# A change to a kernel

A Trainium2 kernel in Tile. Each change is traced through the code before it is run; then its result is given, and at the end why.

## The inputs

From the reference program:

~~~python
D_MODEL = 1024
BATCH = 1
SEQ = 2048
DEPTH = 1
DEC_BATCH = 8
DEC_SEQ = 1
PAST_LEN = 16384
PAGE_SIZE = 128
D_MIX = D_MODEL
D_S5 = D_MIX // 2
S5_CH = 16
S5_GROUPS = D_S5 // S5_CH
S5_STATE = 64
D_POOL = D_MIX - D_S5
POOL_WINDOWS = (2, 4, 8, 16)
N_POOL = len(POOL_WINDOWS)
POOL_CH = D_POOL // N_POOL
POOL_BUF = max(POOL_WINDOWS) - 1
D_FF = ((8 * D_MODEL // 3 + 127) // 128) * 128
CONV_W = 3
EPS = 1e-6
DT_MIN = 1e-3
DT_MAX = 1e-1
kernel_name = "hymba_s5_pool_convffn_step"
_drawn_inputs = setup_inputs
def setup_inputs(seed: int = 0) -> dict:
    key = jax.random.key(seed)
    ks = jax.random.split(key, 32)
    f32 = jnp.float32
    nrm = lambda k, s, sc: jax.random.normal(k, s, f32) * sc
    n_idx = jnp.arange(S5_STATE, dtype=f32)
    return {
        "x_prompt": nrm(ks[0], (BATCH, SEQ, D_MODEL), 1.0),
        "x_sample": nrm(ks[1], (DEC_BATCH, DEC_SEQ, D_MODEL), 1.0),
        "state_s5_re": nrm(ks[2], (DEPTH, DEC_BATCH, S5_GROUPS, S5_STATE), 0.3),
        "state_s5_im": nrm(ks[3], (DEPTH, DEC_BATCH, S5_GROUPS, S5_STATE), 0.3),
        "state_pool": nrm(ks[4], (DEPTH, DEC_BATCH, POOL_BUF, D_POOL), 1.0),
        "state_ffn_conv": nrm(ks[5], (DEPTH, DEC_BATCH, CONV_W - 1, 2 * D_FF), 1.0),
        "norm_mix_g": 1.0 + nrm(ks[6], (DEPTH, D_MODEL), 0.02),
        "w_in": nrm(ks[7], (DEPTH, D_MODEL, D_MIX), D_MODEL ** -0.5),
        "s5_a_re": -0.5 + nrm(ks[8], (DEPTH, S5_GROUPS, S5_STATE), 0.01),
        "s5_a_im": math.pi * n_idx + nrm(ks[9], (DEPTH, S5_GROUPS, S5_STATE), 0.01),
        "s5_log_dt": jax.random.uniform(ks[10], (DEPTH, S5_GROUPS), f32,
                                         math.log(DT_MIN), math.log(DT_MAX)),
        "s5_b_re": nrm(ks[11], (DEPTH, S5_GROUPS, S5_STATE, S5_CH), (2 * S5_CH) ** -0.5),
        "s5_b_im": nrm(ks[12], (DEPTH, S5_GROUPS, S5_STATE, S5_CH), (2 * S5_CH) ** -0.5),
        "s5_c_re": nrm(ks[13], (DEPTH, S5_GROUPS, S5_CH, S5_STATE), (2 * S5_STATE) ** -0.5),
        "s5_c_im": nrm(ks[14], (DEPTH, S5_GROUPS, S5_CH, S5_STATE), (2 * S5_STATE) ** -0.5),
        "s5_d": nrm(ks[15], (DEPTH, D_S5), 1.0),
        "s5_w_glu": nrm(ks[16], (DEPTH, D_S5, D_S5), D_S5 ** -0.5),
        "pool_w": nrm(ks[17], (DEPTH, N_POOL, POOL_CH, POOL_CH), POOL_CH ** -0.5),
        "pool_scale": 1.0 + nrm(ks[18], (DEPTH, D_POOL), 0.02),
        "w_out": nrm(ks[19], (DEPTH, D_MIX, D_MODEL), D_MIX ** -0.5),
        "norm_ffn_g": 1.0 + nrm(ks[20], (DEPTH, D_MODEL), 0.02),
        "ffn_w_up": nrm(ks[21], (DEPTH, D_MODEL, 2 * D_FF), D_MODEL ** -0.5),
        "ffn_conv_w": nrm(ks[22], (DEPTH, CONV_W, 2 * D_FF), CONV_W ** -0.5),
        "ffn_conv_b": nrm(ks[23], (DEPTH, 2 * D_FF), 0.02),
        "ffn_w_down": nrm(ks[24], (DEPTH, D_FF, D_MODEL), D_FF ** -0.5),
        "norm_final_g": 1.0 + nrm(ks[25], (D_MODEL,), 0.02),
    }
def setup_inputs(seed=0):
    import zlib
    import numpy as np
    out = dict(_drawn_inputs(seed))
    spreads = {}
    factors = {'norm_mix_g': 2.707,
     's5_a_re': 52.978,
     'pool_scale': 5.183,
     'norm_ffn_g': 9.559,
     'ffn_conv_b': 13.408,
     'norm_final_g': 21.176,
     's5_c_re': 6.534,
     's5_c_im': 6.32}
    for name, (base, spread) in spreads.items():
        noise = np.random.default_rng([zlib.crc32(name.encode()), seed]).standard_normal(out[name].shape)
        drawn = base * np.exp(spread * noise) if base else spread * noise
        out[name] = __import__('jax').numpy.asarray(drawn.astype(out[name].dtype))
    for name, factor in factors.items():
        out[name] = (out[name] * factor).astype(out[name].dtype)
    return out
~~~

## The kernel

This version passes the check below. Parts that the changes do not touch are left out, as marked.

~~~python
from contextlib import ExitStack
import numpy as np
import concourse.bacc as bacc
import concourse.bass as bass
import concourse.tile as tile
from concourse import mybir
from concourse.bass_utils import run_bass_kernel_spmd
F32 = mybir.dt.float32
F32R = mybir.dt.float32r
I32 = mybir.dt.int32
AF = mybir.ActivationFunctionType
ALU = mybir.AluOpType
AX = mybir.AxisListType
PSUM = bass.MemoryType.PSUM
DRAM = bass.MemoryType.DRAM
D = 1024
# ... lines 17 to 19 left out
G = 32
# ... lines 21 to 23 left out
HJ = NJ // 2
O_11, O_21, O_22, O_T1, O_T2, O_T3, O_T4 = range(7)
EPS = 1e-6
KT = D // 128
SUBS = [(0, 512), (512, 512), (1024, 512), (1536, 264), (1800, 256)]
HALVES = [[0, 1], [2, 3, 4]]
CSUBS = [(256 * i, 256) for i in range(6)] + [(1536, 264), (1800, 256)]
PARTS = [[0, 1], [2, 3], [4, 5], [6], [7]]
CW = 264
PLO = ()
UNITS = [(0, 256, 256), (512, 256, 256), (1024, 256, 256), (1536, 264, 256)]
WINDOWS = (2, 4, 8, 16)
C_G1, C_G2, C_GF, C_PS, C_CW, C_CB, C_N = 0, 8, 16, 24, 28, 28 + 132, 28 + 132 + 44
P_BX, P_BXS, P_CL, P_CLS, P_N = 96, 96 + 512, 96 + 1024, 96 + 1536, 96 + 2048
# ... lines 38 to 44 stand in the diff
    es = ExitStack()
    with es:
        dram = es.enter_context(tc.tile_pool(name="dram", bufs=1, space=DRAM))
        u_d = [[dram.tile([128, 8, 128], F32, name=f"u_d{m}_{h}") for h in range(2)] for m in range(4)]
        us_d = [dram.tile([128, NS], F32, name=f"us_d{m}") for m in range(4)]
        y_d = [[dram.tile([8, 128, 128], F32, name=f"y_d{m}_{h}") for h in range(2)] for m in range(4)]
        ys_d = [dram.tile([128, NS], F32, name=f"ys_d{m}") for m in range(4)]
        z_d = [dram.tile([4, 128, n], F32, name=f"z_d{i}") for i, (_, n) in enumerate(CSUBS)]
        x1_d = [dram.tile([KT, 128, n], F32, name=f"x1_d{i}") for i, (_, n) in enumerate(CSUBS)]
        xn_d = [dram.tile([KT, 128, n], F32, name=f"xn_d{i}") for i, (_, n) in enumerate(CSUBS)]
        op_d = [dram.tile([7, HJ, 128, n], F32, name=f"op_d{i}") for i, (_, n, _) in enumerate(UNITS)]
        x2_d = [dram.tile([4, 128, n], F32, name=f"x2_d{i}") for i, (_, n) in enumerate(CSUBS)]
        ops_d = [dram.tile([128, 4, OPW], F32, name=f"ops_d{q}") for q in range(8)]
        tab_d = [dram.tile([128, 2, 4, 128], F32, name=f"tab_d{q}") for q in range(8)]
        const = es.enter_context(tc.tile_pool(name="const", bufs=1))
        ones = const.tile([128, 128], F32, name="ones")
        P.memset(ones, 1.0)
        cst = const.tile([128, C_N], F32, name="cst")
        def col(c0, i):
            return cst[:, c0 + i:c0 + i + 1]
        ep = ExitStack()
        psA = ep.enter_context(tc.tile_pool(name="psA", bufs=3, space=PSUM))
        def split(hi, lo, src, eng=None):
            S.copy(out=hi, in_=src)
            (eng or V).tensor_tensor(out=lo, in0=src, in1=hi.bitcast(F32), op=ALU.subtract)
        def split_scaled(hi, lo, src, g):
            S.activation(out=hi, in_=src, func=AF.Copy, scale=g)
            V.scalar_tensor_tensor(out=lo, in0=src, scalar=g, in1=hi.bitcast(F32), op0=ALU.mult, op1=ALU.subtract)
        def mm3(ps, w, r):
            K = len(r)
            for k in range(K):
                wh, wl = w(k)
                rh, rl = r[k]
                T.matmul(ps, lhsT=wh, rhs=rh, start=k == 0, stop=False)
                T.matmul(ps, lhsT=wh, rhs=rl, start=False, stop=False)
                T.matmul(ps, lhsT=wl, rhs=rh, start=False, stop=k == K - 1)
        def load_w(pool, src, kk, tag, eng=None, bufs=None):
            raw = pool.tile([128, kk, 128], F32, tag=tag + "r", name=tag + "r")
            Y.dma_start(out=raw, in_=src)
            hi = pool.tile([128, kk, 128], F32R, tag=tag + "h", name=tag + "h", bufs=bufs)
            lo = pool.tile([128, kk, 128], F32R, tag=tag + "l", name=tag + "l", bufs=bufs)
            split(hi, lo, raw, eng)
# ... lines 87 to 92 stand in the diff
            v = misc.tile([128, 8], F32, tag="rs_v", name="rs_v")
            s = misc.tile([128, 8], F32, tag="rs_s", name="rs_s")
            r = misc.tile([128, 8], F32, tag="rs_r", name="rs_r")
            v, s, r = v[:, :nb], s[:, :nb], r[:, :nb]
            V.tensor_scalar(out=v, in0=ssum, scalar1=1.0 / D, scalar2=EPS, op0=ALU.mult, op1=ALU.add)
            S.activation(out=s, in_=v, func=AF.Sqrt)
            V.reciprocal(out=r, in_=s)
            V.tensor_tensor(out=s, in0=r, in1=r, op=ALU.mult)
            V.tensor_tensor(out=s, in0=s, in1=v, op=ALU.mult)
# ... lines 102 to 110 left out
        def rstd_from(acc, out, n):
            nb = (n + 127) // 128
            ps = psm[0].tile([128, 512], F32, tag="ms", name="ps_st")
            if n % 128:
                V.memset(ps[:, 0:nb], 1.0)
            for b in range(nb):
                w = min(128, n - b * 128)
                T.matmul(ps[0:w, b:b + 1], lhsT=acc[:, b * 128:b * 128 + w], rhs=ones[:, 0:1], start=True, stop=True)
            rstd_bcast(ps[:, 0:nb], out, n)
        def y_load(ce, i):
            t0, n = CSUBS[i]
            last = i == len(CSUBS) - 1
            npt = n - NS if last else n
            half = t0 // 1024
            c0, ncn = (t0 - half * 1024) // 8, npt // 8
            out = []
            for m in range(4):
                yr = ce.tile([128, CW], F32, tag=f"yr{m}", name="yr")
                yh, yl = (ce.tile([128, CW], F32R, tag=f"y{x}{m}", name=f"y{x}") for x in "hl")
                Y.dma_start(out=yr[:, 0:npt].rearrange("p (t c) -> p t c", t=8),
                            in_=y_d[m][half][:, :, c0:c0 + ncn].rearrange("t p c -> p t c"))
                def nat(t):
                    return t[:, 0:npt].rearrange("p (c t) -> p c t", t=8)
                yv = yr[:, 0:npt].rearrange("p (t c) -> p c t", t=8)
                split(nat(yh), nat(yl), yv)
                if last:
                    Y.dma_start(out=yr[:, npt:n], in_=ys_d[m])
                    split(yh[:, npt:n], yl[:, npt:n], yr[:, npt:n])
                out.append((yh[:, :n], yl[:, :n], yr, yv))
            return out
        el = ExitStack()
        cA = el.enter_context(tc.tile_pool(name="cA", bufs=1))
        sp = el.enter_context(tc.tile_pool(name="sp", bufs=1, reuse_waits="tile"))
        epw = ExitStack()
        psW = epw.enter_context(tc.tile_pool(name="psW", bufs=1, space=PSUM, side="right"))
        ec = es.enter_context(ExitStack())
        with ExitStack() as er_:
            xp = er_.enter_context(tc.tile_pool(name="xp", bufs=2, side="right"))
            wp = er_.enter_context(tc.tile_pool(name="wp", bufs=2, side="right"))
            exa = ExitStack()
            xpa = exa.enter_context(tc.tile_pool(name="xpa", bufs=1))
            epar = ExitStack()
            par = epar.enter_context(tc.tile_pool(name="par", bufs=1))
# ... lines 154 to 158 left out
            def prep_x(i):
                t0, n = SUBS[i]
                tiles = []
                acc = xp.tile([128, 512], F32, tag="acc", name="acc", bufs=1)
                for k in range(KT):
# ... lines 164 to 168 left out
                    Y.dma_start(out=raw[:, :n], in_=a["xT"][k, :, t0:t0 + n])
                    if i < 4:
                        pool = xp if i % 2 else xpa
                        hi = pool.tile([128, 520], F32R, tag=f"xh{k}", name="xh", bufs=1)
                        lo = pool.tile([128, 520], F32R, tag=f"xl{k}", name="xl", bufs=1)
                        pair[k] = (hi, lo)
                    else:
                        hi, lo = (t[:, SUBS[3][1]:] for t in pair[k])
                    split_scaled(hi[:, :n], lo[:, :n], raw[:, :n], col(C_G1, k))
                    tiles.append((hi[:, :n], lo[:, :n]))
                    if k == 0:
                        S.activation(out=acc[:, :n], in_=raw[:, :n], func=AF.Square)
                    else:
                        sq = xp.tile([128, 512], F32, tag="sq", name="sq")
                        S.activation(out=sq[:, :n], in_=raw[:, :n], func=AF.Square)
                        P.tensor_tensor(out=acc[:, :n], in0=acc[:, :n], in1=sq[:, :n], op=ALU.add)
# ... lines 185 to 191 left out
                rstd_from(acc[:, :n], rs[:, :n], n)
                rst[i] = rs
            Y.dma_start(out=cst, in_=a["cst"])
            wts[0] = load_w(wp, a["w_in"][0], KT, "w")
# ... lines 196 to 206 left out
            def s5_params(par, tmp):
                prm = tmp.tile([128, P_CL], F32, name="prm")
# ... lines 209 to 217 left out
                def new(ring=False):
                    if ring:
                        return tmp.tile([128, 32], F32, name="qr", tag="qr", bufs=4)
                    cnt[0] += 1
                    return tmp.tile([128, 32], F32, name=f"q{cnt[0]}", tag=f"q{cnt[0]}")
# ... lines 223 to 243 left out
                def exp(x):
# ... lines 245 to 247 left out
                    r = stt(k, 2.12194440054690583e-4, r)
                    p = poly(r, [1 / 5040., 1 / 720., 1 / 120., 1 / 24., 1 / 6., 0.5, 1.0, 1.0])
                    e = ts(k, 127.0, 8388608.0, ALU.add, ALU.mult, ring=True)
                    ei = tmp.tile([128, 32], I32, name="ei")
                    V.tensor_copy(out=ei, in_=e)
                    return tt(p, ei.bitcast(F32), ALU.mult)
                dt = exp(ld)
                er = exp(tt(dt, ar, ALU.mult))
                PH = tmp.tile([128, 9, G], F32, name="PH")
                V.tensor_tensor(out=PH[:, 0, :], in0=dt, in1=ai, op=ALU.mult)
# ... lines 258 to 264 stand in the diff
                    V.tensor_scalar(out=o, in0=x, scalar1=m, scalar2=b, op0=op0, op1=op1)
                def st9(o, x, m, y, op0=ALU.mult, op1=ALU.add):
                    V.scalar_tensor_tensor(out=o, in0=x, scalar=m, in1=y, op0=op0, op1=op1)
                def rnd9(o, x, m):
                    ts9(o, x, m, 12582912.0)
                    ts9(o, o, 1.0, -12582912.0)
                def poly9(o, x, cs):
                    ts9(o, x, cs[0], cs[1])
                    for c_ in cs[2:]:
                        V.tensor_tensor(out=o, in0=o, in1=x, op=ALU.mult)
                        ts9(o, o, 1.0, c_)
                rnd9(k9, PH, 0.6366197723675814)
                st9(r9, k9, -1.5703125, PH)
                st9(r9, k9, -4.837512969970703125e-4, r9)
                st9(r9, k9, -7.54978995489188216e-8, r9)
                rnd9(q9, k9, 0.25)
                st9(q9, q9, -4.0, k9)
                V.tensor_tensor(out=a9, in0=r9, in1=r9, op=ALU.mult)
                poly9(c9, a9, [1 / 40320., -1 / 720., 1 / 24., -0.5, 1.0])
                poly9(s9, a9, [1 / 362880., -1 / 5040., 1 / 120., -1 / 6., 1.0])
                V.tensor_tensor(out=s9, in0=s9, in1=r9, op=ALU.mult)
                V.tensor_tensor(out=a9, in0=q9, in1=q9, op=ALU.mult)
                ts9(o9, a9, 1.0, None, ALU.is_equal, ALU.bypass)
                ts9(a9, a9, 4.0, None, ALU.is_equal, ALU.bypass)
                V.tensor_tensor(out=r9, in0=s9, in1=c9, op=ALU.subtract)
                V.tensor_tensor(out=r9, in0=r9, in1=o9, op=ALU.mult)
                V.tensor_tensor(out=c9, in0=c9, in1=r9, op=ALU.add)
                V.tensor_tensor(out=s9, in0=s9, in1=r9, op=ALU.subtract)
                st9(b9, q9, 1.0, a9, ALU.is_equal, ALU.add)
                ts9(b9, b9, -2.0, 1.0)
                V.tensor_tensor(out=c9, in0=c9, in1=b9, op=ALU.mult)
                st9(b9, q9, -1.0, a9, ALU.is_equal, ALU.add)
                ts9(b9, b9, -2.0, 1.0)
                V.tensor_tensor(out=s9, in0=s9, in1=b9, op=ALU.mult)
                c, s = c9[:, 0, :], s9[:, 0, :]
                V.tensor_scalar(out=q9, in0=s9, scalar1=sg, scalar2=None, op0=ALU.mult)
# ... lines 301 to 304 left out
                ta0 = tmp.tile([128, 2, G, 4], F32, name="ta0")
# ... lines 306 to 316 left out
                t4 = tmp.tile([128, 4, G], F32, name="t4")
                def cm(o, n, x):
# ... lines 319 to 321 left out
                    V.tensor_tensor(out=t4[:, :n], in0=xi_, in1=yi, op=ALU.mult)
                    V.tensor_tensor(out=PR[:, o:o + n, :], in0=xr_, in1=yr, op=ALU.mult)
                    V.tensor_tensor(out=PR[:, o:o + n, :], in0=PR[:, o:o + n, :], in1=t4[:, :n], op=ALU.subtract)
                    V.tensor_tensor(out=t4[:, :n], in0=xi_, in1=yr, op=ALU.mult)
                    V.tensor_tensor(out=PI[:, o:o + n, :], in0=xr_, in1=yi, op=ALU.mult)
                    V.tensor_tensor(out=PI[:, o:o + n, :], in0=PI[:, o:o + n, :], in1=t4[:, :n], op=ALU.add)
# ... lines 328 to 355 left out
                tb = tmp.tile([128, G, CH], F32, name="tb")
# ... lines 357 to 368 left out
            def s5_build(qd):
# ... lines 370 to 373 left out
                ops = sp.tile([128, 4, OPW], F32, tag="ops", name="ops", bufs=2)
# ... lines 375 to 384 left out
                Z = ops[:, :, 256:400].rearrange("p g (t h) -> p g t h", h=CH)
# ... lines 386 to 388 left out
                P.memset(ops[:, :, 128:256], 0.0)
# ... lines 390 to 393 left out
                S.copy(out=ops[:, :, 0:128], in_=ps)
                pk = psm[0].tile([128, 4, 128], F32, tag="ms", name="ps_kt")
                for i in range(4):
                    T.matmul(pk[0:16, i, :], lhsT=q["BX"][:, g0 + i, :], rhs=ops[:, i, 256:384], start=True, stop=True)
# ... lines 398 to 402 left out
                for s in range(8):
                    Y.dma_start(out=ops[s:128:8, :, 128 + s * 16:256], in_=kt[:, :, 0:128 - s * 16])
                Y.dma_start(out=ops_d[qd], in_=ops)
# ... lines 406 to 411 left out
                lds[0, qd] = [None, ops, tab]
# ... lines 413 to 417 left out
            def s5_load(half, qd):
                m, r0 = qd // 2, (qd % 2) * 64
                U = sp.tile([128, 4, 144], F32, tag="U", name="U", bufs=2)
# ... lines 421 to 430 left out
                ops = sp.tile([128, 4, OPW], F32, tag="ops", name="opsl", bufs=2)
                Y.dma_start(out=ops, in_=ops_d[qd])
                tab = sp.tile([128, 2, 4, 128], F32, tag="tab", name="tabl", bufs=2)
                Y.dma_start(out=tab, in_=tab_d[qd])
                lds[half, qd] = [U, ops, tab]
            def v4(x):
                return x.rearrange("p (b j) c -> p b j c", j=2)
            def s5_scan(half, qd):
                U, ops, tab = lds[half, qd]
# ... lines 440 to 450 left out
                for i in range(4):
                    T.matmul(w[:, i // 2, (i % 2) * 136:(i % 2) * 136 + n], lhsT=ops[:, i, 0:128], rhs=U[:, i, 8:8 + n],
# ... lines 453 to 476 left out
                H = sp.tile([128, 4, 137], F32, tag="H", name="H", bufs=2)
# ... lines 478 to 484 left out
                lds[half, qd].append(H)
            def s5_out(half, qd):
                U, ops, tab, H = lds.pop((half, qd))
# ... lines 488 to 492 left out
                for i in range(4):
                    yo = yps[:, i // 2, (i % 2) * 136:(i % 2) * 136 + n]
                    T.matmul(yo, lhsT=ops[:, i, 128:256], rhs=U[:, i, o:136], start=True, stop=False)
                    T.matmul(yo, lhsT=ops[:, i, 272:400], rhs=H[:, i, o:136], start=False, stop=True)
# ... lines 497 to 506 left out
            def pool_path(i, m, ps):
                t0, n = SUBS[i]
# ... lines 509 to 548 left out
            def pool_z(i, m, pl):
                t0, n = SUBS[i]
# ... lines 551 to 553 left out
                S.activation(out=zt[:, :n], in_=pz[:, :n], func=AF.Copy, scale=col(C_PS, m))
                o = 0
                for c in PARTS[i]:
                    w = CSUBS[c][1]
# ... lines 558 to 562 left out
            def unit(half, m, i, wt):
                t0, n = SUBS[i]
                x = len(spare)
                if 3 <= x < 7:
                    if x % 2:
                        spare.append(psW.tile([128, 2, 512], F32, tag="W" if x == 3 else "Yp", name="ps_sp"))
                    else:
                        spare.append(spare[-1])
                    ps = spare[-1][:, (x + 1) % 2, :]
                else:
                    spare.append(None)
                    ps = psA.tile([128, 512], F32, tag="mm", name="ps_in")
                mm3(ps[:, :n], wt, xr[i])
                if m >= 4:
                    pl = pool_path(i, m - 4, ps)
                    later.append(lambda: pool_z(i, m - 4, pl))
# ... lines 579 to 584 left out
                c0 = (t0 - half * 1024) // 8
# ... lines 586 to 598 left out
            def units(half, ms, subs=None, k=1):
                for m in ms:
                    if m not in wts:
                        wts[m] = load_w(wp, a["w_in"][m], KT, "w", P if half else V)
                for i in subs or HALVES[half]:
                    for m in ms:
# ... lines 605 to 608 left out
                        for _ in range(k):
                            back()
                if subs is None or subs[-1] == HALVES[half][-1]:
# ... lines 612 to 614 left out
            def back():
                if bg:
                    p = tc.cur_priority
                    tc.cur_priority = p + BGO
                    bg.pop(0)()
                    tc.cur_priority = p
            def s5_queue(half):
                out = []
                for q in range(10):
                    if q < 8:
                        out.append(lambda q=q: s5_load(half, q))
                    if 1 <= q < 9:
                        out.append(lambda q=q - 1: s5_scan(half, q))
                    if 2 <= q:
                        out.append(lambda q=q - 2: s5_out(half, q))
                return out
            wts[1] = load_w(wp, a["w_in"][1], KT, "w")
# ... lines 632 to 634 left out
            with tc.tile_pool(name="tmp", bufs=1) as tmp:
                s5_params(par, tmp)
            units(0, (2,))
            vp = er_.enter_context(tc.tile_pool(name="vp", bufs=1, side="right"))
            for q in range(10):
                if q < 8:
                    bg.append(lambda q=q: (s5_build(q), s5_load(0, q)))
                if 1 <= q < 9:
                    bg.append(lambda q=q - 1: s5_scan(0, q))
                if 2 <= q:
                    bg.append(lambda q=q - 2: s5_out(0, q))
# ... lines 646 to 655 left out
            while bg:
                back()
# ... lines 658 to 660 left out
            ce = ec.enter_context(tc.tile_pool(name="ce", bufs=1, reuse_waits="tile"))
            wg = []
            for e in range(4):
                raw = xp.tile([128, 4, 128], F32, tag="xraw", name="wgr", bufs=3)
                Y.dma_start(out=raw, in_=a["w_glu"][e])
                hi, lo = (ce.tile([128, 4, 128], F32R, name=f"wg{e}{x}") for x in "hl")
                split(hi, lo, raw, P)
                wg.append(lambda k, hi=hi, lo=lo: (hi[:, k, :], lo[:, k, :]))
            y0 = y_load(ce, 0)
# ... lines 670 to 672 left out
        def s5_end():
            while bg:
                back()
            Y.dma_start(out=a["st_p"], in_=hcar)
            sn = cA.tile([128, G, NS], F32, name="sn")
            sw = cA.tile([128, G], F32, name="sw")
            V.tensor_scalar(out=sw, in0=pwr["a1"][1], scalar1=pwr["sg"], scalar2=None, op0=ALU.mult)
            V.tensor_tensor(out=sn, in0=hs[:, 0], in1=pwr["a1"][0].unsqueeze(2).to_broadcast([128, G, NS]), op=ALU.mult)
            V.tensor_tensor(out=bus, in0=bus, in1=sn, op=ALU.add)
            V.tensor_tensor(out=sn, in0=hs[:, 1], in1=sw.unsqueeze(2).to_broadcast([128, G, NS]), op=ALU.mult)
# ... lines 683 to 693 stand in the diff
                lo = cw.tile([128, kk, 128], F32R, name=f"{tag}l")
# ... lines 695 to 701 stand in the diff
                turn[0] += 1
                x = len(psC) > 1 and turn[0] % 7 > 2
                return psC[x].tile([128, 512], F32, tag="mm", name=name)
            def gate_in(i, y):
                t0, n = CSUBS[i]
                last = i == len(CSUBS) - 1
                npt = n - NS if last else n
                g = []
# ... lines 710 to 716 stand in the diff
                    ps = ps_c("ps_g")
                    mm3(ps[:, :n], wg[e], [t[:2] for t in y])
                    sg_ = ct("sg", bufs=2, pool=ce)
                    S.activation(out=sg_[:, :n], in_=ps[:, :n], func=AF.Sigmoid)
                    yr, yv = y[e][2:]
                    V.tensor_tensor(out=sg_[:, 0:npt].rearrange("p (c t) -> p c t", t=8),
# ... lines 723 to 735 stand in the diff
                    Y.dma_start(out=xt[:, :n], in_=a["xT"][d, :, t0:t0 + n])
                    ps = ps_c("ps_o")
                    mm3(ps[:, :n], lambda k: wo[d]((k + 4) % 8), g)
                    V.tensor_tensor(out=x1[:, d, :n], in0=ps[:, :n], in1=xt[:, :n], op=ALU.add)
# ... lines 740 to 750 stand in the diff
                for d in range(KT):
                    V.scalar_tensor_tensor(out=x1[:, d, :n], in0=x1[:, d, :n], scalar=col(C_G2, d), in1=rs[:, :n],
                                           op0=ALU.mult, op1=ALU.mult)
# ... lines 754 to 770 stand in the diff
        with ExitStack() as eb:
            rp = eb.enter_context(tc.tile_pool(name="rp", bufs=10, reuse_waits="tile"))
# ... lines 773 to 778 stand in the diff
                   for s_ in ("right", "left")]
            def raw_tile():
                return rp.tile([128, 2 * 264], F32, tag="raw", name="raw")
            def tap(k, j):
                return cst[:, C_CW + k * 44 + j:C_CW + k * 44 + j + 1]
            def sample_base():
                sc = []
                for k in range(2):
                    r = raw_tile()[:, 0:2 * NJ * NS].rearrange("p (j n) -> p j n", n=NS)
                    Y.dma_start(out=r, in_=a["s_conv"][:, k])
                    sc.append(r)
                Y.dma_start(out=a["nc_s"][:, 0], in_=sc[1])
                def cb(c0):
                    return cst[:, c0:c0 + 44].unsqueeze(2).to_broadcast([128, 2 * NJ, NS])
                tb = raw_tile()[:, 0:2 * NJ * NS].rearrange("p (j n) -> p j n", n=NS)
                P.tensor_tensor(out=base, in0=sc[0], in1=cb(C_CW), op=ALU.mult)
# ... lines 795 to 805 stand in the diff
                        r = raw_tile()[:, 0:2 * n].rearrange("p (k c) -> p k c", k=2)
                        if m < n:
                            P.memset(r[:, :, m:n], 0.0)
                        Y.dma_start(out=r[:, :, :m], in_=xn_d[c][k0:k0 + 2].rearrange("k p n -> p k n"))
                        return r
                    def sp2(o, src):
                        hi, lo = ops[o]
                        split(hi[:, 2 * q:2 * q + 2], lo[:, 2 * q:2 * q + 2], src, P if o == "t3" else V)
                    def sub(x, y, eng):
                        r = raw_tile()[:, 0:2 * n].rearrange("p (k c) -> p k c", k=2)
                        eng.tensor_tensor(out=r, in0=x, in1=y, op=ALU.subtract)
# ... lines 817 to 828 left out
                    sp2("21", r21)
                    sp2("22", r22)
                    t4 = sub(r21, t2, P)
                    sp2("t4", t4)
                return ops
            def prep_w(j):
                raws = {}
                for b, o in enumerate(("11", "21", "22", "12")):
                    r = raw_tile()[:, 0:512]
                    Y.dma_start(out=r, in_=a["w_up"][j, b])
# ... lines 839 to 846 stand in the diff
                def comb(x, y, op):
                    r = raw_tile()[:, 0:512]
                    P.tensor_tensor(out=r, in0=x, in1=y, op=op)
                    return r
                spw("11", raws["11"])
                s1 = comb(raws["21"], raws["22"], ALU.add)
                s2 = comb(s1, raws["11"], ALU.subtract)
                spw("s2", s2)
                spw("s1", s1)
                s3 = comb(raws["11"], raws["21"], ALU.subtract)
# ... lines 857 to 861 left out
                return ops
# ... lines 863 to 865 left out
            def unit_up(j, i, W, H):
                t0, n, n2 = UNITS[i]
# ... lines 868 to 870 left out
                hg, hv = (b2.tile([128, 2 + 520], F32, tag=f"hup{x}", name="hup") for x in "gv")
                for h, jj in ((hg, j), (hv, NJ + j)):
                    P.tensor_copy(out=h[:, 0:2], in_=hcr[:, jj, :])
                u2, u4 = (b2.tile([128, 264], F32, tag=t, name=t) for t in ("u2", "u4"))
                def prod(w, h):
                    ps = psB[w in ("12", "s4", "22")].tile([128, 512], F32, tag="mm", name="ps_u")[:, :n]
                    (wh, wl), (hh, hl) = W[w], H[h]
                    for k in range(4):
                        T.matmul(ps, lhsT=wh[:, k], rhs=hh[:, k], start=k == 0, stop=False)
                        T.matmul(ps, lhsT=wh[:, k], rhs=hl[:, k], start=False, stop=False)
                        T.matmul(ps, lhsT=wl[:, k], rhs=hh[:, k], start=False, stop=k == 3)
                    return ps
                def cp(ps, tag):
                    t = b2.tile([128, 264], F32, tag=tag, name=tag, bufs=2 if tag == "p1" else 1)[:, :n]
                    S.copy(out=t, in_=ps)
                    return t
                def add(eng, o, x, y, op=ALU.add):
                    m = o.shape[-1]
                    eng.tensor_tensor(out=o, in0=x[:, :m], in1=y[:, :m], op=op)
# ... lines 890 to 899 left out
                add(V, hv[:, 2:2 + n], prod("22", "t4"), u2)
                cv = []
                for h, jj in ((hg, j), (hv, NJ + j)):
                    t = (b2 if cv else b3).tile([128, 528], F32, tag="cv" + str(len(cv)), name="cv", bufs=2 if cv else 4)
                    S.activation(out=t[:, :npt], in_=h[:, 2:2 + npt], func=AF.Identity, scale=tap(2, jj), bias=col(C_CB, jj))
# ... lines 905 to 908 left out
                    cv.append(t)
# ... lines 910 to 925 left out
                ga, gb = gvs.pop(i), cv[0]
# ... lines 927 to 939 left out
            H = [prep_h(0, 0), None]
            for ps_ in range(2):
                edge = [(0, (0, 1)), (HJ, (0, 1))]
                mid = [(j, (0, 1)) for x in range(1, HJ - 1 + ps_) for j in (x, x + HJ)]
                end = [(HJ - 1, (0, 1)), (NJ - 1, (0,)), (NJ - 1, (1,))]
                for x, (j, ss) in enumerate(edge + mid + (end if ps_ == 0 else [])):
                    if not (ps_ == 0 and (j, ss) == end[2]):
                        W = prep_w(j)
                    if x == 0:
# ... lines 949 to 955 stand in the diff
            Y.dma_start(out=a["nc_p"], in_=hps)
            Y.dma_start(out=a["nc_s"][:, 1], in_=hsn)
        with ExitStack() as ed:
            dA = ed.enter_context(tc.tile_pool(name="dA", bufs=2, reuse_waits="tile"))
            dB = ed.enter_context(tc.tile_pool(name="dB", bufs=2, reuse_waits="tile"))
            d2 = ed.enter_context(tc.tile_pool(name="d2", bufs=2, side="right", reuse_waits="tile"))
            psD = [ed.enter_context(tc.tile_pool(name="psD0", bufs=4, space=PSUM, side="right", reuse_waits="tile")),
                   ed.enter_context(tc.tile_pool(name="psD1", bufs=3, space=PSUM, reuse_waits="tile"))]
            psm[0] = ed.enter_context(tc.tile_pool(name="psM2", bufs=1, space=PSUM, reuse_waits="tile"))
# ... lines 965 to 969 left out
            def weights(op, p):
# ... lines 971 to 982 left out
                hi, lo = (ring(x, [128, HJ, 128], F32R, 1, 4) for x in ("wh", "wl"))
                split(hi, lo, r.rearrange("p (k m) -> p k m", k=HJ))
                return hi, lo
            def acts(op, i):
                n = UNITS[i][1]
                out = []
                for k0, k1 in ((0, 6), (6, HJ)):
                    K = k1 - k0
                    r = ring("br", [128, 6 * 264], F32, 2, 0)[:, 0:K * n].rearrange("p (k n) -> p k n", k=K)
                    Y.dma_start(out=r, in_=op_d[i][op, k0:k1].rearrange("k p n -> p k n"))
                    hi, lo = (ring(f"b{x}", [128, 6 * 264], F32R, 2, 2)[:, 0:K * n]
                              .rearrange("p (k n) -> p k n", k=K) for x in "hl")
                    split(hi, lo, r)
                    out += [(hi[:, k], lo[:, k]) for k in range(K)]
                return out
            first = (weights(0, 0), acts(O_11, 0))
            VU = [d2.tile([128, 4, 264], F32, tag=f"V{i}", name="V", bufs=1) for i in range(4)]
            U4 = [d2.tile([128, 4, 264], F32, tag=f"U{i}", name="U", bufs=1) for i in range(4)]
            ssq = [d2.tile([128, 264], F32, tag=f"ss{c}", name="ss", bufs=1) for c in range(8)]
            def residual(c, d, x):
                n = CSUBS[c][1]
                xt = d2.tile([128, 264], F32, tag="xt", name="xt1")[:, :n]
                Y.dma_start(out=xt, in_=x1_d[c][d])
# ... lines 1006 to 1008 left out
                else:
                    sq = d2.tile([128, 264], F32, tag="sq", name="sq")[:, :n]
                    S.activation(out=sq, in_=x, func=AF.Square)
                    P.tensor_tensor(out=ssq[c][:, :n], in0=ssq[c][:, :n], in1=sq, op=ALU.add)
            def final(c, top):
                t0, n = CSUBS[c]
                rs = d2.tile([128, 264], F32, tag="rs", name="rs")
                rstd_from(ssq[c][:, :n], rs[:, :n], n)
                low = d2.tile([128, 4, 264], F32, tag="low", name="low")
                Y.dma_start(out=low[:, :, :n], in_=x2_d[c].rearrange("k p n -> p k n"))
                for h, x in enumerate((low, top)):
                    for d in range(4):
                        V.scalar_tensor_tensor(out=x[:, d, :n], in0=x[:, d, :n], scalar=col(C_GF, 4 * h + d), in1=rs[:, :n],
                                               op0=ALU.mult, op1=ALU.mult)
                    Y.dma_start(out=a["yT"][4 * h:4 * h + 4, :, t0:t0 + n].rearrange("k p n -> p k n"), in_=x[:, :, :n])
# ... lines 1024 to 1028 left out
            for name, wop, bop in steps:
                W = {}
                for i, (t0, n, n2) in enumerate(UNITS):
# ... lines 1032 to 1035 left out
                    for p in range(4):
# ... lines 1037 to 1040 left out
                        wh, wl = W[p]
                        mm3(ps, lambda k: (wh[:, k], wl[:, k]), r)
# ... lines 1043 to 1045 left out
                        elif name in ("p2", "p3"):
                            c = 2 * i + (name == "p3")
                            m = CSUBS[c][1]
# ... lines 1049 to 1067 left out
def _tile_w(w, kk):
    k, m = w.shape
    return np.ascontiguousarray(w.reshape(kk, 128, m // 128, 128).transpose(2, 1, 0, 3))
def _cols(v):
    return v.reshape(-1, 128).T
def layout(i):
    f = {k: np.asarray(v) for k, v in i.items()}
    x = np.concatenate([f["x_prompt"][0], f["x_sample"][:, 0]], axis=0)
    o = {"xT": np.ascontiguousarray(x.T).reshape(KT, 128, TOK)}
    perm = np.arange(512).reshape(8, 4, 16).transpose(0, 2, 1).reshape(512)
    o["w_in"] = _tile_w(f["w_in"][0], KT)
    o["w_glu"] = _tile_w(f["s5_w_glu"][0][perm][:, perm], 4)
    o["pool_w"] = np.ascontiguousarray(f["pool_w"][0])
    o["w_out"] = _tile_w(np.concatenate([f["w_out"][0][:512][perm], f["w_out"][0][512:]]), KT)
    wu = _tile_w(f["ffn_w_up"][0], KT).reshape(2, NJ, 128, 2, 512)
# ... lines 1083 to 1097 left out
    hr, hi = (f[n][0].transpose(2, 1, 0) for n in ("state_s5_re", "state_s5_im"))
    o["s5h"] = np.ascontiguousarray(np.stack([np.concatenate([hr, hi]), np.concatenate([hi, hr])], axis=1))
# ... lines 1100 to 1106 left out
OUTS = {
    "yT": (KT, 128, TOK), "st_p": (128, G), "st_s": (128, G, NS), "np_p": (4, 128, 15), "np_s": (4, 128, NS, 15),
# ... lines 1109 to 1133 left out
~~~

## The check

Each version is built for the chip and then run in the instruction-level simulator with its race detector on. The run must end, and the outputs must be finite and agree with the reference within bounds. A version can fail by a data race, a semaphore race, a deadlock, NaN or inf, wrong values, a read of memory that it has not written, or a refusal by the build. The simulator fills memory that was never written with NaN and refuses most reads of bytes that still belong to an earlier tile. Tile gives a tile its slot at its first write; tiles of one tag take their slots in the order in which the code first writes them, while other ready work may be reordered; a deadlock over slots is found when the kernel is built.

## Change 1, to the kernel above

~~~diff
--- before.py
+++ after.py
@@ -38,7 +38,6 @@
 OPW = 400
 BGO = 50
 XHP = 1
-GHN = 7
 def build(tc, a):
     nc = tc.nc
     V, S, P, T, Y = nc.vector, nc.scalar, nc.gpsimd, nc.tensor, nc.sync
@@ -87,6 +86,7 @@
             return lambda k: (hi[:, k, :], lo[:, k, :])
         misc = es.enter_context(tc.tile_pool(name="misc", bufs=2))
         psm = [ep.enter_context(tc.tile_pool(name="psM", bufs=1, space=PSUM, reuse_waits="tile"))]
+        rs_last = const.tile([128, 256], F32, name="rs_last")
         ident = const.tile([128, 128], F32, name="ident")
         def rstd_bcast(ssum, out, n):
             nb = (n + 127) // 128
@@ -258,7 +258,8 @@
                 for j in range(8):
                     V.tensor_scalar(out=PH[:, 1 + j, :], in0=PH[:, 0, :], scalar1=float(8 << j), scalar2=None, op0=ALU.mult)
                 W9 = [128, 9, G]
-                k9, r9, o9, s9, a9, b9 = (tmp.tile(W9, F32, name=f"n{x}") for x in "krosab")
+                k9, r9, s9, a9, b9 = (tmp.tile(W9, F32, name=f"n{x}") for x in "krsab")
+                o9 = PH
                 q9 = tmp.tile(W9, F32, name="nq")
                 c9 = par.tile(W9, F32, name="nc")
                 def ts9(o, x, m, b, op0=ALU.mult, op1=ALU.add):
@@ -683,11 +684,11 @@
             V.tensor_tensor(out=bus, in0=bus, in1=sn, op=ALU.add)
             Y.dma_start(out=a["st_s"], in_=bus)
         if True:
-            cw = ec.enter_context(tc.tile_pool(name="cw", bufs=1, side="right", reuse_waits="tile"))
+            cws = [ec.enter_context(tc.tile_pool(name=f"cw{x}", bufs=1, side="right", reuse_waits="tile")) for x in range(2)]
             c2 = ec.enter_context(tc.tile_pool(name="c2", bufs=1, side="right", reuse_waits="tile"))
             ecr = ExitStack()
             cr = ecr.enter_context(tc.tile_pool(name="cr", bufs=2, side="right", reuse_waits="tile"))
-            def res_w(src, kk, tag, eng):
+            def res_w(src, kk, tag, eng, cw):
                 raw = cr.tile([128, kk, 128], F32, tag="wr", name=tag + "r")
                 Y.dma_start(out=raw, in_=src)
                 hi = cw.tile([128, kk, 128], F32R, name=f"{tag}h")
@@ -695,7 +696,7 @@
                 split(hi, lo, raw, eng)
                 return lambda k: (hi[:, k, :], lo[:, k, :])
             def ct(tag, dt=F32, bufs=1, pool=None):
-                return (pool or c2).tile([128, CW], dt, tag=tag, name=tag, bufs=bufs)
+                return (pool or c2).tile([128, 256 if pool is c3 else CW], dt, tag=tag, name=tag, bufs=bufs)
             psC = [psA]
             turn = [0]
             def ps_c(name):
@@ -710,7 +711,7 @@
                 for e in range(4):
                     zr = ct("zr", bufs=2)
                     Y.dma_start(out=zr[:, :n], in_=z_d[i][e])
-                    zh, zl = (ct(f"g{x}{4 + e}", F32R, pool=c3 if i % 2 and e < GHN - 4 else None) for x in "hl")
+                    zh, zl = (ct(f"g{x}{4 + e}", F32R, pool=c3 if i % 2 and e < 3 else None) for x in "hl")
                     split(zh[:, :n], zl[:, :n], zr[:, :n])
                     g.append((zh[:, :n], zl[:, :n]))
                 for e in range(4):
@@ -723,13 +724,14 @@
                                     in0=sg_[:, 0:npt].rearrange("p (c t) -> p c t", t=8), in1=yv, op=ALU.mult)
                     if last:
                         V.tensor_tensor(out=sg_[:, npt:n], in0=sg_[:, npt:n], in1=yr[:, npt:n], op=ALU.mult)
-                    gh, gl = (ct(f"g{x}{e}", F32R, pool=c3 if i % 2 and e < GHN else ce) for x in "hl")
+                    gh, gl = (ct(f"g{x}{e}", F32R, pool=c3 if i % 2 else ce) for x in "hl")
                     split(gh[:, :n], gl[:, :n], sg_[:, :n])
                     g.append((gh[:, :n], gl[:, :n]))
                 return g
-            def out_proj(i, g):
+            pend = []
+            def out_proj(i, g, nxt):
                 t0, n = CSUBS[i]
-                acc = ct("acc")
+                acc = ct("acc", bufs=2)
                 x1 = c2.tile([128, KT, CW], F32, tag="x1", name="x1", bufs=2)
                 for d in range(KT):
                     xt = ct("xt", bufs=2)
@@ -740,11 +742,25 @@
                     if d == 0:
                         S.activation(out=acc[:, :n], in_=x1[:, d, :n], func=AF.Square)
                     else:
-                        sq = ct("sq", bufs=2)
+                        sq = ct("sq", bufs=1)
                         S.activation(out=sq[:, :n], in_=x1[:, d, :n], func=AF.Square)
                         P.tensor_tensor(out=acc[:, :n], in0=acc[:, :n], in1=sq[:, :n], op=ALU.add)
-                    if d % 2:
+                    if d % 3:
                         back()
+                    if d == 1:
+                        for f in pend:
+                            f()
+                        pend.clear()
+                    if d == 3:
+                        nxt()
+                    if i == len(CSUBS) - 1 and d % 2:
+                        Y.dma_start(out=x1_d[i][d - 1:d + 1].rearrange("k p n -> p k n"), in_=x1[:, d - 1:d + 1, :n])
+                if i == len(CSUBS) - 1:
+                    rstd_from(acc[:, :n], rs_last, n)
+                else:
+                    pend.append(lambda: norm_out(i, x1, acc))
+            def norm_out(i, x1, acc):
+                t0, n = CSUBS[i]
                 Y.dma_start(out=x1_d[i].rearrange("k p n -> p k n"), in_=x1[:, :, :n])
                 rs = ct("rs")
                 rstd_from(acc[:, :n], rs[:, :n], n)
@@ -754,17 +770,20 @@
                 Y.dma_start(out=xn_d[i].rearrange("k p n -> p k n"), in_=x1[:, :, :n])
             wo = []
             for d in range(8):
-                wo.append(res_w(a["w_out"][d], KT, f"wo{d}", P if d % 2 else V))
+                wo.append(res_w(a["w_out"][d], KT, f"wo{d}", P if d % 2 else V, cws[d // 4]))
             ecr.close()
             c3 = ec.enter_context(tc.tile_pool(name="c3", bufs=1, side="right", reuse_waits="tile"))
-            for i in range(len(CSUBS)):
-                g = gate_in(i, y_load(ce, i) if i else y0)
-                back()
-                out_proj(i, g)
-                if i == 3:
+            gates = {0: gate_in(0, y0)}
+            def gate_next(i):
+                if i == 4:
                     s5_end()
                     epw.close()
                     psC.append(el.enter_context(tc.tile_pool(name="psC", bufs=4, space=PSUM, side="right")))
+                if i < len(CSUBS):
+                    gates[i] = gate_in(i, y_load(ce, i))
+                back()
+            for i in range(len(CSUBS)):
+                out_proj(i, gates.pop(i), lambda: gate_next(i + 1))
         ec.close()
         el.close()
         ep.close()
@@ -773,6 +792,7 @@
             ha = eb.enter_context(tc.tile_pool(name="ha", bufs=1, reuse_waits="tile"))
             hc = eb.enter_context(tc.tile_pool(name="hc", bufs=1, reuse_waits="tile"))
             hp = eb.enter_context(tc.tile_pool(name="hp", bufs=1, reuse_waits="tile"))
+            bw = eb.enter_context(tc.tile_pool(name="bw", bufs=8, side="right", reuse_waits="tile"))
             b2 = eb.enter_context(tc.tile_pool(name="b2", bufs=2, side="right", reuse_waits="tile"))
             b3 = eb.enter_context(tc.tile_pool(name="b3", bufs=2, side="right", reuse_waits="tile"))
             psB = [eb.enter_context(tc.tile_pool(name=f"psB{s_}", bufs=4, space=PSUM, side=s_, reuse_waits="tile"))
@@ -795,11 +815,20 @@
                 P.tensor_tensor(out=tb, in0=sc[1], in1=cb(C_CW + 44), op=ALU.mult)
                 P.tensor_tensor(out=base, in0=base, in1=tb, op=ALU.add)
                 P.tensor_tensor(out=base, in0=base, in1=cb(C_CB), op=ALU.add)
+            def late_norm(k):
+                c = len(CSUBS) - 1
+                n = CSUBS[c][1]
+                r = raw_tile()[:, 0:2 * n].rearrange("p (k c) -> p k c", k=2)
+                Y.dma_start(out=r, in_=x1_d[c][k:k + 2].rearrange("k p n -> p k n"))
+                for h in range(2):
+                    V.scalar_tensor_tensor(out=r[:, h], in0=r[:, h], scalar=col(C_G2, k + h), in1=rs_last,
+                                           op0=ALU.mult, op1=ALU.mult)
+                Y.dma_start(out=xn_d[c][k:k + 2].rearrange("k p n -> p k n"), in_=r)
             def prep_h(i, s):
                 _, n, n2 = UNITS[i]
                 ops = {}
                 for o in ("11", "t2", "t1", "t3", "21", "22", "t4"):
-                    ops[o] = [(hp if s else b2 if o == "t4" else hc if o in ("21", "22") else ha).tile([128, 4, 264 if s else 256], F32R, tag=f"b{o}{x}{s}",
+                    ops[o] = [(hp if s else hc if o in ("21", "22", "t4") else ha).tile([128, 4, 264 if s else 256], F32R, tag=f"b{o}{x}{s}",
                                                                          name=f"b{o}{x}{s}", bufs=1)[:, :, :n] for x in "hl"]
                 for q in range(2):
                     def ld(c, k0, m):
@@ -839,8 +868,8 @@
                     raws[o] = r
                 ops = {}
                 def spw(o, src):
-                    hi = b2.tile([128, 4, 128], F32R, tag="wh", name="wh", bufs=8)
-                    lo = b2.tile([128, 4, 128], F32R, tag="wl", name="wl", bufs=8)
+                    hi = bw.tile([128, 4, 128], F32R, tag="wh", name="wh")
+                    lo = bw.tile([128, 4, 128], F32R, tag="wl", name="wl")
                     src = src.rearrange("p (k m) -> p k m", k=4)
                     split(hi, lo, src, P if o in PLO else V)
                     ops[o] = (hi, lo)
@@ -949,7 +978,9 @@
                         H[1] = prep_h(2 * ps_ + 1, 1)
                     for s in ss:
                         unit_up(j, 2 * ps_ + s, W, H[s])
-                    if ps_ == 0 and x == 4:
+                    if ps_ == 0 and 4 <= x < 4 + 4:
+                        late_norm(2 * (x - 4))
+                    if ps_ == 0 and x == 4 + 5:
                         sample_base()
                     if ps_ == 0 and (j, ss) == end[1]:
                         H[0] = prep_h(2, 0)
~~~

### Trace

1. The diff, hunk by hunk.
- `GHN = 7` goes.
- `rs_last` [128,256] F32 joins `const` (1024 B).
- `o9` becomes an alias of `PH`, so tile `no` (9*32*4 = 1152 B) goes from `tmp`.
- `cw` becomes two pools `cws`; `res_w` takes the pool as an argument.
- `ct` gives width 256 in `c3`.
- `gate_in` uses `e < 3`, and all e for g0..g3, on odd i.
- `out_proj` gains `nxt` and `pend`; `acc` has 2 buffers, `sq` has 1; `back()` runs on `d % 3`; the norm moves into `norm_out`.
- The last block writes `x1_d[7]` in pairs and leaves its reciprocal root in `rs_last`.
- The driver becomes `gates`/`gate_next`.
- FFN: pool `bw` holds `wh`/`wl`; tag `t4` moves to `hc`; `late_norm` fills `xn_d[7]`; `sample_base` moves to x == 9.

2. `o9 = PH`: is PH still wanted when o9 is written? Its printed readers are `rnd9(k9, PH, ...)` and `st9(r9, k9, -1.5703125, PH)`, both before `ts9(o9, a9, 1.0, None, ...)`. The only o9 reader is `V.tensor_tensor(out=r9, in0=r9, in1=o9, ...)`. All are on VectorE, with dependencies tracked on one tile. Lines 301 to 304 and later are left out; no printed line there reads PH.

3. Widths in `c3`. Odd i are 1, 3, 5, 7, and `CSUBS` gives n = 256 for each. The 264 block is i = 6, which is even and lies in `ce`/`c2` at CW. `GHN - 4` was 3 and `e < GHN` was always true, so placement is unchanged. `ct` reads the name `c3` only when called, and the first call is `gate_in(0, y0)`, after `c3` is assigned. Closed.

4. The lookahead order. Trip i = 0: d = 0..3 matmuls, then `nxt()` calls `gate_next(1)`, which emits `gate_in(1, ...)`, then d = 4..7 still read gates 0. Do the gates of 1 land on those of 0? Odd gates use `c3` for g4, g5, g6 and g0..g3; even ones use `c2` and `ce`. The exception is e = 3 of the first loop: tags `gh7`, `gl7` lie in `c2` with one buffer for both parities. The new g7 is written in code before the old g7's last reads.

5. Is that a slot cycle? The new g7 split waits for the release of the old g7, that is, for the d = 7 matmuls of `out_proj(i)`. Those need an `mm` bank, `xt`, `wo` and old gates. Within one pool the `mm` tag is first written in code order, so while `ps_c` draws on `psA` alone the four `ps_g` tiles of gate i+1 come before `ps_o` of d = 4. Each `ps_g` needs only `wg[e]` and y. It is freed by the Sigmoid into `sg` (2 buffers), which is freed by the split into g0..g3 of the opposite parity, last held by block i-1, whose `out_proj` is complete in code. None of that needs g7.

6. The other user of a g7 wait is `zr`, 2 buffers. Its e = 3 tile takes the slot of e = 1, freed by a split into `g5`, which is not shared with block i. The e = 3 tile is then held until g7 is free; the next `zr` writer is block i+2. On ScalarE and VectorE the waiting copy can be passed by other ready work. So the chain is matmuls d = 4..7 → release → split → `out_proj(i+1)`, with no edge back. The cost is delay.

7. y tiles: `y_load(ce, i + 1)` takes single-buffer tags whose last readers are in `gate_in(i)`, already traced earlier. No crossing.

8. `x1` and `acc`, 2 buffers. `out_proj(1)` at d = 0 writes the second slot; at d = 1 `norm_out(0)` reads x1(0) and acc(0). `out_proj(2)` at d = 0 needs slot 0, last used by `norm_out(0)`, earlier in code. The same holds at the last trip: `norm_out(6)` runs at d = 1 of 7, so `pend` ends empty. `sq` with one buffer is a plain ScalarE write followed by a GpSimd read.

9. Closures. `lambda: norm_out(i, x1, acc)` binds `out_proj`'s own locals, one set per call. `lambda: gate_next(i + 1)` reads the driver's i but is called inside the same trip. `gate_next(8)` skips loading and only calls `back()`. `gates.pop(i)` finds key i, set at d = 3 of trip i-1.

10. Is half 1 of `y_d` written before it is loaded? CSUBS[4] starts at 1024, so half = 1. `gate_next(4)` calls `s5_end()` first, which drains `bg` with every remaining `s5_out`, then closes `epw`, then loads. Blocks 1 to 3 read half 0, drained earlier by `while bg: back()`. PSUM: psA 3 + psM 1 + psC 4 = 8 banks, after psW closes.

11. The last block. At d = 1, 3, 5, 7 the DMA stores `x1[:, d - 1:d + 1, :n]`, both already written and not scaled. `rs_last` gets n = 256 columns, its whole width. The body of `rstd_bcast` that writes `out` is partly left out; earlier callers pass a slice of the same shape.

12. Who writes `xn_d[7]` before its reader? `late_norm` runs at x = 4..7 of pass 0 with k = 0, 2, 4, 6: all eight rows. UNITS[3] spans CSUBS 6 and 7 and is loaded by `prep_h(3, 1)` at pass 1, x = 0. `prep_h(0)`, `(1)`, `(2)` touch blocks 0 to 5. The Trainium skill's DMA page says that two DMAs on one queue are not ordered and the dependent one must wait on the semaphore; here both accesses name the same DRAM tile, whose dependencies are tracked. `x1_d[7]` stays unscaled, as `residual` wants.

13. Operands of `late_norm`: r is [128,2,256], `r[:, h]` and `rs_last` are [128,256], `col(C_G2, k + h)` is [128,1]; VectorE on SBUF, all starting at partition 0. It takes one raw tile of the ring of 10 and keeps it for no later code.

14. `sample_base` at x = 9: pass 0 lists 2 + 18 + 3 = 23 entries, so x = 9 occurs. The sample columns belong to the 264-to-512 tail of unit 3, in pass 1.

15. Space. FFN: `t4` and `wh`/`wl` only change pool; growth is 1024 B. Projection phase: acc +1056, sq -1056, c3 14*32 = 448 less, rs_last +1024, net +576 B. Parameter phase: -1152 + 1024. Totals cannot be formed, since pools there are partly left out. On the right side c3 at 14336 B follows the closed `cr`.

16. Forecast: no fault was found. The riskiest access is the g7 tile rewritten ahead of its old readers; it is closed because `ps_g`, `sg` and g0..g3 of the next block never need g7, so the old readers can finish. What remains is an unseen space limit, or a slot order in the builder that is stricter than stated.

Verdict before the run: it passes the check (chance of passing: 77 in 100).

### Result

The version passed the check.

## Why change 1 passed

A near version produced NaN or inf:

~~~text
NonfiniteError: y_d2_1_74 has 32768 nan elements, 100%
~~~

From that version to this one (the hunks that bear on the fault; 8 others are left out):

~~~diff
--- before.py
+++ after.py
@@ -750,8 +752,10 @@
                             f()
                         pend.clear()
-                    if d == 4:
+                    if d == 3:
                         nxt()
+                    if i == len(CSUBS) - 1 and d % 2:
+                        Y.dma_start(out=x1_d[i][d - 1:d + 1].rearrange("k p n -> p k n"), in_=x1[:, d - 1:d + 1, :n])
                 if i == len(CSUBS) - 1:
-                    norm_out(i, x1, acc)
+                    rstd_from(acc[:, :n], rs_last, n)
                 else:
                     pend.append(lambda: norm_out(i, x1, acc))
@@ -767,9 +771,13 @@
             wo = []
             for d in range(8):
-                wo.append(res_w(a["w_out"][d], KT, f"wo{d}", P if d % 2 else V))
+                wo.append(res_w(a["w_out"][d], KT, f"wo{d}", P if d % 2 else V, cws[d // 4]))
             ecr.close()
             c3 = ec.enter_context(tc.tile_pool(name="c3", bufs=1, side="right", reuse_waits="tile"))
             gates = {0: gate_in(0, y0)}
             def gate_next(i):
+                if i == 4:
+                    s5_end()
+                    epw.close()
+                    psC.append(el.enter_context(tc.tile_pool(name="psC", bufs=4, space=PSUM, side="right")))
                 if i < len(CSUBS):
                     gates[i] = gate_in(i, y_load(ce, i))
@@ -777,8 +785,4 @@
             for i in range(len(CSUBS)):
                 out_proj(i, gates.pop(i), lambda: gate_next(i + 1))
-                if i == 3:
-                    s5_end()
-                    epw.close()
-                    psC.append(el.enter_context(tc.tile_pool(name="psC", bufs=4, space=PSUM, side="right")))
         ec.close()
         el.close()
~~~

The easiest place to break is the read of the S5 output for block 4. `out_proj` now runs `nxt()` at `d == 3`, so `gate_next(4)` loads y for block 4 inside `out_proj(3)`. `CSUBS[4]` starts at 1024, so `half = t0 // 1024` is 1 and the source is `y_d[m][1]`. Closures still in `bg` may be the ones that produce those tiles. A DRAM read depends only on writes already traced, so the drain must be called before the load in code order. `if i == 4: s5_end()` inside `gate_next` does that, since `s5_end` begins `while bg: back()` and `gates[i] = gate_in(i, y_load(ce, i))` follows it.

In the near version `s5_end()` stood in the driver under `if i == 3`, after `out_proj(3)` returned, while the load was already traced at `d == 4`. Its message fits: `y_d2_1` is m = 2, half 1. Block 4 has npt = 256, so `ncn` = 32, and 8 × 128 × 32 = 32768, exactly the slice that `y_load` reads, all NaN. That m = 0 and 1 are not the ones named likely means their `s5_out` closures had already been popped. The ordering rule comes from Tile's tracing of accesses in code order, the NaN from the checker's fill.

The trace in hindsight. Step 10 decided it: `gate_next(4)` "calls `s5_end()` first, which drains `bg` with every remaining `s5_out`", then loads. The near version made that call only after the load.

Step 14 is false in "the 264-to-512 tail of unit 3": TOK is 1800 + 256 = 2056, so the eight sample columns are 512 to 519 of unit 3. Its conclusion that they fall in pass 1 stands.

Step 2 is incomplete in its list of printed readers of `PH`: the `V.tensor_scalar` that fills rows 1 to 8 reads `PH[:, 0, :]` too, also before the write to `o9`, so its conclusion stands. Steps 2 and 11 rested partly on left-out lines (the later uses of `PH`, the body of `rstd_bcast`). Step 15 had no total. The pass settles, for this build and the simulator, the space doubt, the shared g7 slot of steps 4 to 6 and the reuse of `PH`. The chip itself was not run.

To carry over. When a load is moved earlier as lookahead in a kernel with a queue of deferred closures, check that every closure writing its DRAM source is called before the load in code order, at the trip where the source half changes.
